# A change to a kernel

A Trainium2 kernel in Tile. Each change is traced through the code before it is run; then its result is given, and at the end why.

## The inputs

From the reference program:

~~~python
D_MODEL = 1024
BATCH = 1
SEQ = 512
DEPTH = 1
CHUNK = 64
LEFT_CHUNKS = 8
BAND = LEFT_CHUNKS + 1
N_HEADS = 16
HEAD_DIM = 64
D_ATTN = N_HEADS * HEAD_DIM
MAX_REL = 128
D_RNN = D_MODEL
N_RG_BLOCKS = 16
RG_BLOCK = D_RNN // N_RG_BLOCKS
CONV_W = 4
RG_C = 8.0
D_FF = ((8 * D_MODEL // 3 + 255) // 256) * 256
IN_COLS = 3 * D_ATTN + 2 * D_RNN + 2 * D_MODEL
EPS = 1e-6
NEG_INF = -1e30
kernel_name = "hybrid_chunked_attn_rglru_gated_block"
_drawn_inputs = setup_inputs
def setup_inputs(seed: int = 0) -> dict:
    key = jax.random.key(seed)
    ks = jax.random.split(key, 20)
    L = DEPTH
    def nrm(k, shape, fan_in):
        return jax.random.normal(k, shape, jnp.float32) * (fan_in ** -0.5)
    x = jax.random.normal(ks[0], (BATCH, SEQ, D_MODEL), jnp.float32)
    norm_mix_g = 1.0 + 0.05 * jax.random.normal(ks[1], (L, D_MODEL), jnp.float32)
    w_in = nrm(ks[2], (L, D_MODEL, IN_COLS), D_MODEL)
    b_merge = 0.01 * jax.random.normal(ks[3], (L, 2 * D_MODEL), jnp.float32)
    rel_table = 0.5 * jax.random.normal(ks[4], (L, N_HEADS, 2 * MAX_REL + 1), jnp.float32)
    w_attn_out = nrm(ks[5], (L, D_ATTN, D_MODEL), D_ATTN)
    conv_w = nrm(ks[6], (L, CONV_W, D_RNN), CONV_W)
    conv_b = 0.01 * jax.random.normal(ks[7], (L, D_RNN), jnp.float32)
    w_rg_r = nrm(ks[8], (L, N_RG_BLOCKS, RG_BLOCK, RG_BLOCK), RG_BLOCK)
    b_rg_r = 0.01 * jax.random.normal(ks[9], (L, D_RNN), jnp.float32)
    w_rg_i = nrm(ks[10], (L, N_RG_BLOCKS, RG_BLOCK, RG_BLOCK), RG_BLOCK)
    b_rg_i = 0.01 * jax.random.normal(ks[11], (L, D_RNN), jnp.float32)
    u = jax.random.uniform(ks[12], (L, D_RNN), jnp.float32, 0.9, 0.999)
    a0 = u ** (1.0 / RG_C)
    rg_lambda = jnp.log(a0) - jnp.log1p(-a0)
    w_rnn_out = nrm(ks[13], (L, D_RNN, D_MODEL), D_RNN)
    w_o = nrm(ks[14], (L, D_MODEL, D_MODEL), D_MODEL)
    norm_ffn_g = 1.0 + 0.05 * jax.random.normal(ks[15], (L, D_MODEL), jnp.float32)
    w_ffn_in = nrm(ks[16], (L, D_MODEL, 2 * D_FF), D_MODEL)
    w_ffn_out = nrm(ks[17], (L, D_FF, D_MODEL), D_FF)
    final_norm_g = 1.0 + 0.05 * jax.random.normal(ks[18], (D_MODEL,), jnp.float32)
    return {"x": x, "norm_mix_g": norm_mix_g, "w_in": w_in, "b_merge": b_merge,
            "rel_table": rel_table, "w_attn_out": w_attn_out, "conv_w": conv_w,
            "conv_b": conv_b, "w_rg_r": w_rg_r, "b_rg_r": b_rg_r, "w_rg_i": w_rg_i,
            "b_rg_i": b_rg_i, "rg_lambda": rg_lambda, "w_rnn_out": w_rnn_out, "w_o": w_o,
            "norm_ffn_g": norm_ffn_g, "w_ffn_in": w_ffn_in, "w_ffn_out": w_ffn_out,
            "final_norm_g": final_norm_g}
def setup_inputs(seed=0):
    import zlib
    import numpy as np
    out = dict(_drawn_inputs(seed))
    spreads = {}
    factors = {'norm_mix_g': 2.9,
     'b_merge': 25.827,
     'conv_b': 3.199,
     'b_rg_r': 38.212,
     'b_rg_i': 34.542,
     'norm_ffn_g': 4.39}
    for name, (base, spread) in spreads.items():
        noise = np.random.default_rng([zlib.crc32(name.encode()), seed]).standard_normal(out[name].shape)
        drawn = base * np.exp(spread * noise) if base else spread * noise
        out[name] = __import__('jax').numpy.asarray(drawn.astype(out[name].dtype))
    for name, factor in factors.items():
        out[name] = (out[name] * factor).astype(out[name].dtype)
    return out
~~~

## The kernel

This version passes the check below. Parts that the changes do not touch are left out, as marked.

~~~python
from contextlib import ExitStack
import concourse.bass as bass
import concourse.tile as tile
from concourse import mybir
from concourse._compat import with_exitstack
from concourse.masks import make_identity
F32 = mybir.dt.float32
F32R = mybir.dt.float32r
AF = mybir.ActivationFunctionType
ALU = mybir.AluOpType
PSUM = bass.MemoryType.PSUM
P = 128
D = 1024
S = 512
# ... lines 15 to 18 left out
DFF = 2816
FT = DFF // P
# ... lines 21 to 28 left out
CW = 256
N_PLAIN = 2
# ... lines 31 to 36 left out
def block_kernel(ctx: ExitStack, tc: tile.TileContext, x, norm_mix_g, w_in, b_merge, rel_table,
                 w_attn_out, conv_w, conv_b, w_rg_r, b_rg_r, w_rg_i, b_rg_i, rg_lambda,
                 w_rnn_out, w_o, norm_ffn_g, w_ffn_in, w_ffn_out, final_norm_g, out):
# ... lines 40 to 64 left out
    def mm3(o, sh, sl, mh, ml, start, stop, parts=False):
        pe.matmul(o, sh, mh, start=start, stop=False, skip_group_check=parts)
        pe.matmul(o, sh, ml, start=False, stop=False, skip_group_check=parts)
        pe.matmul(o, sl, mh, start=False, stop=stop, skip_group_check=parts)
    def split(hi, lo, src):
        act.activation(hi, src, AF.Copy)
        dve.tensor_sub(lo, src, f(hi))
    def split_pair(o, src):
        split(o[:, 0], o[:, 1], src)
    def cols(src, col, width=CW):
        return (src, col, width)
    chunks = []
    index = {}
    def plan(name, *parts, rows=0, kts=KT):
        index[name] = len(chunks)
        chunks.append((name, parts, rows, kts))
    for j in range(0, KT, 2):
        plan(f"xr{j}", cols(w_in, C_XR + j * P))
        plan(f"gr{j}", cols(w_in, C_GR + j * P))
        if j < 4:
            plan(f"ga{j}", cols(w_in, C_GA + j * P))
        plan(f"gb{j}", cols(w_in, C_GB + j * P))
    def plan_qk(pr):
        plan(f"qk{pr}", cols(w_in, C_Q + pr * P, P), cols(w_in, C_K + pr * P, P))
    v_groups = ((0, 3), (1, 2))
    v_kinds = ("w11", "t1", "t2", "w22", "t3", "w21", "t4")
    plan_qk(0)
    plan_qk(1)
    for j in range(0, KT, 2):
        plan(f"yb{j}", cols(w_rnn_out, j * P))
    for kind in v_kinds:
        plan(f"v_{kind}")
    for pr in range(2, HEADS // 2):
        plan_qk(pr)
    for j in (4, 6):
        plan(f"ga{j}", cols(w_in, C_GA + j * P))
    for j in range(0, KT, 2):
        plan(f"ya{j}", cols(w_attn_out, j * P))
    o_kinds = ("w11", "w21", "t1", "t2", "w22", "t3", "t4")
    for kind in o_kinds:
        plan(f"o_{kind}")
    f_units = [f"f{w}{n}" for n in range(3) for w in "gu"]
    f_first = ("w11", "w21", "t4", "t1", "t2", "w22", "t3")
    for unit in f_units:
        for kind in f_first if unit == f_units[0] else v_kinds:
            plan(f"{unit}_{kind}")
    plain, paired = list(range(N_PLAIN)), list(range(N_PLAIN, FT // 2))
    def plan_out(cc, i):
        plan(f"fo{cc}_{i}", cols(w_ffn_out, cc * S, S), rows=2 * i * P, kts=2)
    def plan_block(kind, i):
        plan(f"{kind}_{i}", rows=2 * i * P)
    for i in range(FT // 2):
        plan_out(0, i)
    for i in plain[:-2]:
        plan_out(1, i)
    for i in paired:
        plan_block("t12", i)
    for kind in ("t3b", "t4"):
        for i in paired:
            plan_block(kind, i)
    for i in plain[-2:]:
        plan_out(1, i)
    made = []
    whole, every = slice(0, CW), slice(0, S)
    raws = {}
    extra = {}
    def load(name, k):
        _, parts, rows, kts = chunks[index[name]]
        wide = sum(width for *_, width in parts)
        n = min(4 * CW // wide, kts - k)
        at = rows + k * P
        raw = out_raw_home(name) if name[:2] == "fo" else wp.tile([P, n, wide], F32, tag="raw", bufs=3, name=f"raw_{name}_{k}")
        to = 0
        for src, col, width in parts:
            sp.dma_start(out=raw[:, :, to:to + width],
                         in_=src[at:at + n * P, col:col + width].rearrange("(k p) e -> p k e", p=P))
            to += width
        raws[name, k] = raw
    barrier = ["o_w11"]
    spare = [None]
    out_count = [0]
    out_room = [None]
    raw_count = [0]
    def out_raw_home(name):
        n = raw_count[0] = raw_count[0] + (out_room[0] is not None)
        pl, bufs = (out_room[0], 1) if n % 4 == 2 else (wp, 3)
        return pl.tile([P, 2, S], F32, tag="raw", bufs=bufs, name=f"raw_{name}")
    def out_home(name):
        n = out_count[0] = out_count[0] + 1
        pl, bufs = (wp, 4) if n % 7 in (1, 2, 3, 4) else (out_room[0], 3)
        return pl.tile([P, 2, 2, S], F32R, tag="whl", bufs=bufs, name=f"whl_{name}")
    lows = []
# ... lines 157 to 165 stand in the diff
    for g in groups:
        for kind in ("t1", "t2", "t3", "t4"):
            t = dr.tile([P, len(g), S], F32, name=f"out_{kind}_{g[0]}")
            for n, i in enumerate(g):
                out_t[kind, i] = t, n
    def out_t_at(kind, i):
        t, n = out_t[kind, i]
        return t[:, n]
    def out_rows(g, kh, half):
        rows = w_ffn_out[2 * g[0] * P:2 * (g[-1] + 1) * P, half * S:half * S + S]
        return rows.rearrange("(i k p) n -> k p i n", k=2, p=P)[kh]
    def out_copy(kind, g):
        tc.keep_in_program_order(sp.dma_start(out=out_t[kind, g[0]][0][:], in_=out_rows(g, *{"t1": (0, 1), "t2": (1, 1), "t3": (1, 1), "t4": (1, 0)}[kind])))
    def out_add(kind, g, after=None):
        if after is not None:
            cell = cp.tile([P, NT], F32, tag="lsum", bufs=2, name=f"cell_{kind}_{g[0]}")
            tc.keep_in_program_order(pool.tensor_copy(cell[:, 0:1], after))
        what = {"t1": lambda: out_rows(g, 0, 0), "t3": lambda: out_rows(g, 0, 1),
                "t2": lambda: out_t["t1", g[0]][0][:], "t4": lambda: out_t["t2", g[0]][0][:]}[kind]()
        tc.keep_in_program_order(pool.dma_start(out=out_t[kind, g[0]][0][:], in_=what, accum_op=ALU.add, max_dma_last_dim=4096))
    copies = [(out_copy, kind, g) for kinds in (("t1", "t3"), ("t2",), ("t4",)) for g in groups for kind in kinds]
    adds = [(out_add, kind, g) for kinds in (("t1", "t3"), ("t2",), ("t4",)) for g in groups for kind in kinds]
    def step(todo, n=1, **more):
        for _ in range(min(n, len(todo))):
            what, *of = todo.pop(0)
            what(*of, **more)
    def out_sums(name, rows):
        kind, i = name.split("_")
        i = int(i)
        if kind == "t4":
            hl = spare[0].tile([P, 2, S], F32R, tag="act", bufs=13, name=f"whl_{name}")
        else:
            hl = out_home(name)
        if kind == "t4":
            if i not in t4_raw:
                raw = out_raw_home(name)
                for n, i_ in enumerate(paired[i - paired[0]:][:2]):
                    sp.dma_start(out=raw[:, n], in_=out_t_at("t4", i_))
                    t4_raw[i_] = raw[:, n]
            raw = t4_raw[i]
        else:
            raw = out_raw_home(name)
        if kind == "t12":
            sp.dma_start(out=raw[:, 0], in_=out_t_at("t1", i))
            sp.dma_start(out=raw[:, 1], in_=out_t_at("t2", i))
        elif kind == "t3b":
            sp.dma_start(out=raw[:, 0], in_=out_t_at("t3", i))
            sp.dma_start(out=raw[:, 1], in_=w_ffn_out[rows + P:rows + 2 * P, S:])
        else:
# ... lines 215 to 220 stand in the diff
    v_t1, v_t2 = [], []
    def v_raw(kind, kh, half, u):
        raw = wp.tile([P, 2, S], F32, tag="raw", bufs=3, name=f"raw_v_{kind}_{kh}{half}{u}")
        at = kh * S + u * CW
        for n, gr in enumerate(v_groups[half]):
            sp.dma_start(out=raw[:, :, n * CW:(n + 1) * CW],
                         in_=w_in[at:at + CW, C_V + gr * CW:C_V + (gr + 1) * CW].rearrange("(k p) e -> p k e", p=P))
        return raw[:]
    def v_weight_sums(u):
        b11, b12, b22 = v_raw("t", 0, 0, u), v_raw("t", 0, 1, u), v_raw("t", 1, 1, u)
        t1, t2 = (aw.tile([P, 2, S], F32, tag="v", bufs=4, name=f"v_t{n}_{u}")[:] for n in (1, 2))
        dve.tensor_sub(t1, b12, b11)
        dve.tensor_sub(t2, b22, t1)
        v_t1.append(t1)
        v_t2.append(t2)
    def v_weights(kind):
        hl = [wp.tile([P, 2, 2, S], F32R, tag="whl", bufs=4, name=f"whl_v_{kind}_{u}") for u in range(2)]
        for u in range(2):
            if kind == "t1":
                src = v_t1[u]
            elif kind in ("t2", "t4"):
                src = v_t2[u]
            elif kind == "t3":
                src = v_raw(kind, 0, 0, u)
                tc.keep_in_program_order(dve.tensor_sub(src, v_t2[u], src))
            else:
                src = v_raw(kind, int(kind[1]) - 1, int(kind[2]) - 1, u)
                if kind == "w21":
                    dve.tensor_sub(v_t2[u], src, v_t2[u])
            split(hl[u][:, 0], hl[u][:, 1], src)
        return lambda part, k: hl[k // 2][:, part, k % 2]
    kept_sums = {(w, n): dr.tile([2, P, D], F32, name=f"{w}_t{n}") for w, n in (("o", 1), ("o", 2), ("f", 1), ("f", 2), ("f", 3))}
    kept_parts = {(w, n): dr.tile([2, P, 2 * D], F32, name=f"{w}_hl{n}") for w, n in (("o", 3), ("o", 4), ("f", 4))}
    def kept_block(dst, w, kh, half, u):
        at = kh * S + u * CW
        sp.dma_start(out=dst, in_={"o": w_o, "f": w_ffn_in}[w][at:at + CW, half * S:half * S + S].rearrange("(k p) e -> p k e", p=P))
    def sums_kept(pl, w, u):
        tiles = [pl.tile([P, 2, S], F32R, tag=f"b{n}", name=f"{w}_b{n}_{u}")[:] for n in range(4)]
        b11, b12, b21, b22 = (f(b) for b in tiles)
        for n, b in enumerate((b11, b12, b21, b22)):
            kept_block(b, w, n // 2, n % 2, u)
        tc.keep_in_program_order(dve.tensor_sub(b12, b12, b11))
        dve.tensor_sub(b22, b22, b12)
        dve.tensor_sub(b11, b22, b11)
        dve.tensor_sub(b21, b21, b22)
        for n, b in ((1, b12), (2, b22), (3, b11)):
            if (w, n) in kept_sums:
                sp.dma_start(out=kept_sums[w, n][u], in_=b.rearrange("p k e -> p (k e)"))
        for n, hi, lo in ((3, tiles[1], tiles[0]), (4, tiles[3], tiles[2])):
            if (w, n) not in kept_parts:
                continue
            act.activation(hi, f(lo), AF.Copy)
            dve.tensor_sub(lo, f(lo), f(hi))
            for part, o in enumerate((hi, lo)):
                sp.dma_start(out=kept_parts[w, n][u][:, part * D:(part + 1) * D], in_=f(o).rearrange("p k e -> p (k e)"))
    o_room = []
    def kept_weights(w, kind):
        if (w, kind) == ("f", "t4"):
            hl = [[sums_room.tile([P, 2, S], F32R, tag=f"t{1 + u}{part}", bufs=1, name=f"whl_f_t4_{u}{part}") for part in range(2)]
                  for u in range(2)]
            for u in range(2):
                for part in range(2):
                    ins = sp.dma_start(out=f(hl[u][part][:]).rearrange("p k e -> p (k e)"), in_=kept_parts[w, 4][u][:, part * D:(part + 1) * D])
                    if u == part == 0:
                        tc.keep_in_program_order(ins)
            return lambda part, k: hl[k // 2][part][:, k % 2]
        pl, bufs = (o_room[0], 2) if w == "o" and kind in ("w11", "t2", "t4") else (wp, 4)
        hl = [pl.tile([P, 2, 2, S], F32R, tag="whl", bufs=bufs, name=f"whl_{w}_{kind}_{u}") for u in range(2)]
        for u in range(2):
            if kind[0] == "t" and (w, int(kind[1])) in kept_parts:
                sp.dma_start(out=f(hl[u][:]).rearrange("p a k e -> p (a k e)"), in_=kept_parts[w, int(kind[1])][u])
                continue
            raw = wp.tile([P, 2, S], F32, tag="raw", bufs=3, name=f"raw_{w}_{kind}_{u}")
            if kind[0] == "w":
                kept_block(raw[:], w, int(kind[1]) - 1, int(kind[2]) - 1, u)
            else:
                sp.dma_start(out=raw[:].rearrange("p k e -> p (k e)"), in_=kept_sums[w, int(kind[1])][u])
            split(hl[u][:, 0], hl[u][:, 1], raw[:])
        return lambda part, k: hl[k // 2][:, part, k % 2]
    f_sums, f_loads, room = {}, [0], []
    def f_side(unit):
        return S if unit[2] != "2" else (DFF - 4 * S) // 2
    def f_raw(unit, kind, kh, side, u):
        wide = f_side(unit)
        f_loads[0] += 1
        pl, bufs = (room[0], 1) if f_loads[0] % 4 == 0 and room else (wp, 3)
        raw = pl.tile([P, 2, S], F32, tag="raw", bufs=bufs, name=f"raw_{unit}_{kind}_{kh}{side}{u}")
        at, col = kh * S + u * CW, "gu".index(unit[1]) * DFF + int(unit[2]) * 2 * S + side * wide
        sp.dma_start(out=raw[:, :, 0:wide], in_=w_ffn_in[at:at + CW, col:col + wide].rearrange("(k p) e -> p k e", p=P))
        return raw[:, :, 0:wide]
    def f_sum(unit, n, u, a, b):
        t = f_sums[n, u] = sums_room.tile([P, 2, S], F32, tag=f"t{n}{u}", bufs=1, name=f"t{n}_{unit}_{u}")[:, :, 0:f_side(unit)]
        return dve.tensor_sub(t, a, b)
    def f_weights(unit, kind):
        hl = [wp.tile([P, 2, 2, S], F32R, tag="whl", bufs=4, name=f"whl_{unit}_{kind}_{u}")[:, :, :, 0:f_side(unit)]
              for u in range(2)]
        srcs = []
        for u in range(2):
            if kind in ("t1", "t4"):
                src = f_sums[1 if kind == "t1" else 2, u]
            elif kind == "t2":
                tc.keep_in_program_order(f_sum(unit, 2, u, f_raw(unit, kind, 1, 1, u), f_sums[1, u]))
                src = f_sums[2, u]
            elif kind == "t3":
                src = f_raw(unit, kind, 0, 0, u)
                tc.keep_in_program_order(dve.tensor_sub(src, f_sums[2, u], src))
            else:
                src = f_raw(unit, kind, int(kind[1]) - 1, int(kind[2]) - 1, u)
            if kind == "w11":
                tc.keep_in_program_order(f_sum(unit, 1, u, f_raw(unit, kind, 0, 1, u), src))
            if kind == "w21":
                dve.tensor_sub(f_sums[2, u], src, f_sums[2, u])
            if kind in ("w11", "w21"):
                split(hl[u][:, 0], hl[u][:, 1], src)
            else:
                srcs.append(src)
        for u, src in enumerate(srcs):
            split(hl[u][:, 0], hl[u][:, 1], src)
        return lambda part, k: hl[k // 2][:, part, k % 2]
    def prefetch(n):
        while len(made) < min(n, len(chunks), index.get(barrier[0], len(chunks))):
            name, parts, rows, kts = chunks[len(made)]
            if name[:2] == "v_":
                made.append(v_weights(name[2:]))
                continue
            if name[:2] == "o_" or name[:3] == f_units[0]:
                made.append(kept_weights(name[0], name.split("_")[1]))
                continue
            if name[:3] in f_units:
                made.append(f_weights(*name.split("_")))
                continue
            if not parts:
                made.append(out_sums(name, rows))
                continue
            tiles = []
            wide = sum(width for *_, width in parts)
            step = 4 * CW // wide
            for k in range(0, kts, step):
                n_ = min(step, kts - k)
                if name in extra:
                    hl = extra[name].tile([P, 2, n_, wide], F32R, tag="whl", bufs=4, name=f"whl_{name}_{k}")
                elif name[:2] == "fo":
                    hl = out_home(name)
                else:
                    hl = wp.tile([P, 2, n_, wide], F32R, tag="whl", bufs=4, name=f"whl_{name}_{k}")
# ... lines 366 to 373 stand in the diff
        prefetch(index[name] + 1 + ahead)
        if index[name] + 1 == len(made):
            low_parts()
        return made[index[name]]
    def project(o, whl, c, xs, lo=0, hi=S):
        n = len(xs)
        for k in range(n):
            at = slice(c * P, (c + 1) * P)
            mm3(o[:, lo:hi], whl(0, k, at), whl(1, k, at),
                xs[k][:, 0, lo:hi], xs[k][:, 1, lo:hi], k == 0, k == n - 1)
    xt = [nm.tile([P, D], F32, name=f"x{t}") for t in range(NT)]
    for t in range(2):
        sp.dma_start(out=xt[t][:], in_=x[t * P:(t + 1) * P, :])
    idle = tg_.tile([P, S], mybir.dt.bfloat16, tag="tg", name="idle")
    dve.memset(idle[:], 0.0)
    busy = ps.tile([P, S], F32, tag="mm", bufs=4, name="busy")
    for _ in range(16):
        pe.matmul(busy[:], idle[:, 0:P], idle[:], start=True, stop=True)
    gm_r = nm.tile([8, P], F32, name="gm_r")
    act.dma_start(out=gm_r[:], in_=norm_mix_g.rearrange("(t p) -> t p", p=P))
    ident = cp.tile([P, P], F32, name="ident")
    make_identity(nc, ident[:])
    eps_t = cp.tile([P, 1], F32, name="eps_t")
    dve.memset(eps_t[:], EPS)
    warm = cp.tile([P, 1], F32, name="warm")
    act.activation(warm[:], eps_t[:], AF.Sqrt)
    load("xr0", 0)
    load("xr0", 4)
    for t in range(2, NT):
        sp.dma_start(out=xt[t][:], in_=x[t * P:(t + 1) * P, :])
    load("gr0", 0)
    wrg_raw = nm.tile([P, 8, 2, 64], F32, name="wrg_raw")
    for n, w in enumerate((w_rg_r, w_rg_i)):
        pairs = w.rearrange("(t two) d e -> two d t e", two=2)
        sp.dma_start(out=wrg_raw[0:64, :, n, :], in_=pairs[0])
        sp.dma_start(out=wrg_raw[64:128, :, 1 - n, :], in_=pairs[1])
    vr = nm.tile([NV, P], F32, name="vr")
    pool.dma_start(out=vr[V_CW:V_CW + 32, :], in_=conv_w.rearrange("w (t p) -> (w t) p", p=P))
    for at, vec, n in ((V_CB, conv_b, 8), (V_BR, b_rg_r, 8), (V_LAM, rg_lambda, 8), (V_BM, b_merge, 16),
                       (V_GF, norm_ffn_g, 8)):
        pool.dma_start(out=vr[at:at + n, :], in_=vec.rearrange("(t p) -> t p", p=P))
    for n in range(2):
        pool.dma_start(out=vr[V_BI:V_BI + 8, (1 - n) * 64:(1 - n) * 64 + 64],
                       in_=b_rg_i.rearrange("(t two p) -> two t p", two=2, p=64)[n])
    tab = nm.tile([HEADS, 2 * MAXREL + 1], F32, name="tab")
    act.dma_start(out=tab[:], in_=rel_table)
    def rstd(ssq, name):
        sd = cp.tile([P, 1], F32, tag="sd", bufs=4, name=f"sd_{name}")
        act.activation(sd[:], ssq, AF.Sqrt, bias=eps_t[:], scale=1.0 / D)
        rs = cp.tile([P, 1], F32, tag="rs", bufs=4, name=f"rs_{name}")
        dve.reciprocal(rs[:], sd[:])
        return rs
    def norm_half(pl, src, ssq, g, dst, half, name, whole_of, then=None, between=None, order=(0, 2, 4, 6), banks=None):
        xs = []
        for i in range(2):
            t = 2 * half + i
            rs = rstd(ssq[t], f"{name}{t}")
            xsc = pl.tile([P, D], F32, tag="xs", bufs=2, name=f"xs_{name}{t}")
            dve.tensor_scalar(xsc[:], src[t][:], rs[:, 0:1], None, ALU.mult)
            xs.append(xsc)
        if then:
            act.activation(warm[:], rs[:], then)
        for jp in order:
            if between:
                between(jp)
            pts = (banks(jp) if banks else
                   [ps.tile([P, 256], F32, tag=tag, bufs=2, name=f"pt_{name}{half}_{jp + j}") for j, tag in enumerate("ts")])
            pts = [pt[:, 0:256] for pt in pts]
            for i in range(2):
                for j in range(2):
                    pe.transpose(pts[j][:, i * P:(i + 1) * P], xs[i][:, (jp + j) * P:(jp + j + 1) * P], ident[:])
            parted = dst(jp, 0, half) is not None
            if parted:
                for j in range(2):
                    act.activation(dst(jp + j, 0, half), pts[j], AF.Identity, scale=g[:, jp + j:jp + j + 1])
                for j in range(2):
                    dve.scalar_tensor_tensor(dst(jp + j, 1, half), pts[j], g[:, jp + j:jp + j + 1],
                                             f(dst(jp + j, 0, half)), ALU.mult, ALU.subtract)
            for j in range(2):
                act.activation(whole_of(jp + j, half), pts[j], AF.Identity, scale=g[:, jp + j:jp + j + 1])
# ... lines 454 to 469 left out
    def softplus_neg():
# ... lines 471 to 474 left out
        act.activation(e[:], al[:], AF.Exp, scale=-1.0)
        e2 = cp.tile([P, 8], F32, name="sp_e2")
        dve.tensor_scalar(e2[:], e[:], 2.0, None, ALU.add)
# ... lines 478 to 484 left out
        pool.tensor_scalar(poly[:], s2[:], 1.0 / 17, 1.0 / 15, ALU.mult, ALU.add)
        for c in (13, 11, 9, 7, 5, 3):
            pool.tensor_mul(poly[:], poly[:], s2[:])
            pool.tensor_scalar(poly[:], poly[:], 1.0 / c, None, ALU.add)
        pool.tensor_mul(poly[:], poly[:], s2[:])
        pool.tensor_scalar(poly[:], poly[:], 1.0, None, ALU.add)
# ... lines 491 to 503 left out
    def rstds(half):
# ... lines 505 to 510 left out
        act.activation(sd[:, 0:1], q[:, 0:1], AF.Sqrt, bias=eps_t[:], scale=1.0 / D)
# ... lines 512 to 515 left out
        dve.tensor_tensor_reduce(junk[:, high], b[:, high], b[:, high], 1.0, 0.0, ALU.mult, ALU.add, q[:, 2:3])
        dve.tensor_scalar(q[:, 3:4], q[:, 2:3], 1.0 / D, EPS, ALU.mult, ALU.add)
        act.activation(sd[:, 1:2], q[:, 1:2], AF.Sqrt, bias=q[:, 3:4], scale=1.0 / D)
        return sd, rs
    def scaled_rows(half, i, xs, rs, at, eng=None):
        dst, src = xs[i][:, at], xt[2 * half + i][:, at]
        if eng is act:
            act.activation(dst, src, AF.Copy, scale=rs[:, i:i + 1])
# ... lines 524 to 535 left out
    def turned(half, xs, jp):
# ... lines 537 to 540 left out
        for j in range(2):
            act.activation(part_of(jp + j, 0, half), pts[j][:], AF.Identity, scale=gm[:, jp + j:jp + j + 1])
# ... lines 543 to 545 left out
    def part_of(k, part, half):
        return xnT[k][:, part, half * 256:half * 256 + 256]
    def chunk_in_parts(name):
        tiles = [wp.tile([P, 2, 4, CW], F32R, tag="whl", bufs=4, name=f"whl_{name}_{k}") for k in (0, 4)]
        def part(k, n, eng):
# ... lines 551 to 553 left out
            hi, lo, src = tiles[k // 4][:, 0, at], tiles[k // 4][:, 1, at], raws[name, k - k % 4][:, at]
            act.activation(hi, src, AF.Copy)
            eng.tensor_sub(lo, src, f(hi))
# ... lines 557 to 559 left out
        return part
# ... lines 561 to 572 left out
    def gate_weights():
        raw = wrg_raw[:].rearrange("p t a e -> p t (a e)")
        act.activation(wrg[:, 0], raw, AF.Copy)
        pool.tensor_sub(wrg[:, 1], raw, f(wrg[:, 0]))
# ... lines 577 to 614 left out
        src = ext_d[h:h + 1, 0:S]
# ... lines 616 to 623 left out
    def conv_in(j, po_xr):
        xc = rw.tile([P, S], F32, tag="xc", name=f"xc{j}")
        tap = vc[:, V_CW + 24 + j:V_CW + 25 + j]
        act.activation(xc[:], po_xr[:], AF.Identity, bias=vc[:, V_CB + j:V_CB + j + 1], scale=tap)
        return xc
    def conv_taps(j, po_xr, xc):
        for d in range(1, 4):
            at = V_CW + 8 * (3 - d) + j
            dve.scalar_tensor_tensor(xc[:, d:S], po_xr[:, 0:S - d], vc[:, at:at + 1], xc[:, d:S], ALU.mult, ALU.add)
    def conv_out(j, xc):
        xch = rw2.tile([P, 2, S], F32R, tag="xch", name=f"xch{j}")
        act.activation(xch[:, 0], xc[:], AF.Copy)
# ... lines 636 to 641 left out
    def gelu_in(j, po_gr):
        g = rw.tile([P, S], F32, tag="g", name=f"g{j}")
        act.activation(g[:], po_gr[:], AF.Square, scale=(GELU_C * GELU_A) ** 0.5)
        dve.scalar_tensor_tensor(g[:], g[:], GELU_C, po_gr[:], ALU.add, ALU.mult)
        return g
    def gelu_out(g, po_gr):
        act.activation(g[:], g[:], AF.Tanh)
        dve.scalar_tensor_tensor(g[:], g[:], 1.0, po_gr[:], ALU.add, ALU.mult)
# ... lines 650 to 653 left out
    def rnn_gate_products(j, xch, tag):
        pos = [ps.tile([P, S], F32, tag=tag, bufs=4 if tag == "mm" else 2, name=f"rg{j}_{n}") for n in range(2)]
        for n, (wp_, xp) in enumerate(((0, 0), (1, 0), (0, 1))):
            for po, rows in zip(pos, (slice(0, HD), slice(HD, P))):
                ins = pe.matmul(po[:], wrg[rows, wp_, j], xch[rows, xp], start=n == 0, stop=n == 2)
# ... lines 659 to 661 left out
    def rnn_gates(j, xc, pos, g):
        gates = []
        for n in range(2):
            gt = rw.tile([P, S], F32, tag=f"gt{n}", bufs=(2, 3)[n], name=f"gt{j}_{n}")
            for blk, po in enumerate(pos):
                at = (blk + n) % 2 * HD
                act.activation(gt[blk * HD:blk * HD + HD], po[at:at + HD], AF.Tanh,
                               bias=hb[at:at + HD, 8 * n + j:8 * n + j + 1], scale=0.5)
# ... lines 670 to 674 left out
        act.activation(u, tr[:], AF.Tanh, bias=sp2[:, j:j + 1], scale=sp2[:, j:j + 1])
        act.activation(tr[:], tr[:], AF.Exp, bias=spm4[:, j:j + 1], scale=spm4[:, j:j + 1])
        dve.scalar_tensor_tensor(u, tr[:], 1.0, u, ALU.add, ALU.mult)
        a = rw.tile([P, S], F32, tag="a", bufs=3, name=f"a{j}")
        pool.tensor_scalar(a[:], u, -1.0, 1.0, ALU.mult, ALU.add)
        dve.scalar_tensor_tensor(u, u, 2.0, u, ALU.subtract, ALU.mult)
        dve.scalar_tensor_tensor(ti[:], ti[:], 1.0, xc[:], ALU.add, ALU.mult)
        return j, u, a, ti, g
    def rnn_scan(j, u, a, ti, g):
        dve.scalar_tensor_tensor(ti[:], ti[:], 0.5, u, ALU.mult, ALU.mult)
        dve.tensor_tensor_scan(u, a[:], ti[:], 0.0, ALU.mult, ALU.add)
# ... lines 686 to 689 left out
        act.activation(o[:, 0], u, AF.Copy)
# ... lines 691 to 695 left out
    def gates_of(j):
# ... lines 697 to 700 left out
        act.activation(u_pairs[-1][:], u_pairs[-1][:], AF.Sqrt, scale=-1.0)
# ... lines 702 to 721 left out
    def gate(w, j):
        po = tile_of(f"g{'ab'[w]}{j - j % 2}", j % 2, "t" if j < 2 and w == 0 else "mm")
        act.activation((ta, zB)[w][j], po[:], AF.Tanh, bias=hb[:, 16 + 8 * w + j:17 + 8 * w + j], scale=0.5)
# ... lines 725 to 768 left out
    def q_tile(pr):
# ... lines 770 to 772 left out
        for e in range(2):
            own, other = halves(e)
            src = backwards(po[own, :])
            act.activation(blocks(q[own, e]), src, AF.Copy, scale=0.125)
            dve.scalar_tensor_tensor(blocks(q[other, e]), src, 0.125, blocks(f(q[own, e])), ALU.mult, ALU.subtract)
        qk[pr] = [q]
    def k_tile(pr):
# ... lines 780 to 783 left out
        for e in range(2):
            own, other = halves(e)
            act.activation(kh[own, e], po[own, :], AF.Copy)
            dve.tensor_sub(kl[own, e], po[own, :], f(kh[own, e]))
            act.activation(kh[other, e], po[own, :], AF.Copy)
# ... lines 789 to 799 left out
    def x_block(half, kh, part):
        return xn_all[:, 4 * kh:4 * kh + 4, part, half * 256:half * 256 + 256]
    def x_sums():
        s, s3 = (zp.tile([P, 4, 256], F32, tag="late", bufs=2, name=f"v_s{n}")[:] for n in (1, 3))
        out = {}
        def parted(key, src):
            pl, tag = (aw, "v") if key == "s4" else (aw2, "pt")
            hi, lo = (pl.tile([P, 4, 256], F32R, tag=tag, bufs=4, name=f"v_{key}{n}") for n in "hl")
            split(hi[:], lo[:], src)
            out[key] = hi, lo
# ... lines 810 to 814 left out
        add, sub = dve.tensor_add, dve.tensor_sub
        chain(s, (add, x_block(1, 0, 0), x_block(1, 1, 0)), (add, x_block(1, 0, 1)), (add, x_block(1, 1, 1)))
# ... lines 817 to 819 left out
        chain(s3, (sub, x_block(0, 0, 0), x_block(1, 0, 0)), (add, x_block(0, 0, 1)), (sub, x_block(1, 0, 1)))
        chain(s, (sub, x_block(0, 1, 0), s), (add, x_block(0, 1, 1)))
# ... lines 822 to 832 left out
    def v_all(sums):
# ... lines 834 to 836 left out
        def product(banks, kind, rows, start):
            w = weights(f"v_{kind}")
            for a in range(2):
                for k in range(4):
                    if isinstance(rows, str):
                        hi, lo = (o[:, k, a * P:(a + 1) * P] for o in out[rows])
                    else:
                        hi, lo = (x_block(*rows, part)[:, k, a * P:(a + 1) * P] for part in range(2))
                    mm3(banks[a][:], hi, lo, w(0, k), w(1, k), start and k == 0, k == 3, parts=True)
        def keep(o, banks):
            for a in range(2):
                act.activation(o[:, a], banks[a][:], AF.Copy)
        def given(half, side, src):
            for a in range(2):
                for n, gr in enumerate(v_groups[side]):
                    v = vs[gr][2 * half + a]
                    split(v[:, :, 0::3], v[:, :, 1:3], src(a)[:, n * CW:(n + 1) * CW].rearrange("p (a b d) -> p a b d", a=2, b=2))
# ... lines 854 to 864 left out
        product(z_, "t1", "s1", True)
        keep(z1, z_)
        parted("s4", s)
        product(x_, "t2", "s2", False)
# ... lines 869 to 872 left out
        product(x_, "t3", "s3", False)
# ... lines 874 to 880 left out
    def scores(h):
# ... lines 882 to 897 left out
        for qb in range(NT):
# ... lines 899 to 901 left out
            dve.tensor_tensor_reduce(prob[qb][:], scs[qb][:, 0:w], bias[:, S - w:S], -1.0, 3e38, ALU.add, ALU.min, nmax[:, qb:qb + 1])
            act.activation(prob[qb][:], prob[qb][:], AF.Exp, bias=nmax[:, qb:qb + 1], scale=-1.0, accum_out=lsum[:, qb:qb + 1])
# ... lines 904 to 908 left out
    def transposed(h, prob):
        pp = [aw2.tile([P, 2, S], F32R, tag="pt", bufs=4, name=f"pp{h}_{i}") for i in range(3)]
        for i, kbs in enumerate(((0,), (1,), (2, 3))):
# ... lines 912 to 917 left out
            split(pp[i][:, 0, 0:n], pp[i][:, 1, 0:n], pt[:, 0:n])
# ... lines 919 to 922 left out
    def weigh(h, pp):
# ... lines 924 to 929 left out
        for kb in range(NT):
            i, lo, n = ((0, 0, 512), (1, 0, 384), (2, 0, 256), (2, 256, 128))[kb]
            st = vs[pr // 2][kb][:, pr % 2, 2 * e:2 * e + 2].rearrange("p a d -> p (a d)")
            for part in range(2):
                pe.matmul(po[:, S - n:S], st, pp[i][:, part, lo:lo + n], start=kb == 0 and part == 0, stop=kb == NT - 1 and part == 1)
        act.activation(acc[own, :], po[other, :], AF.Copy)
        dve.tensor_add(acc[own, :], po[own, :], acc[own, :])
        if e == 1:
# ... lines 938 to 940 left out
            split(blocks(o[:, 0]), blocks(o[:, 1]), backwards(acc[:]))
# ... lines 942 to 952 left out
    for j in range(KT):
# ... lines 954 to 959 left out
        dve.scalar_tensor_tensor(zB[j], zB[j], 1.0, po[:], ALU.add, ALU.mult)
# ... lines 961 to 980 left out
    for j in range(KT):
        py = mm_tile(f"po_ya{j}")
        project(py, weights(f"ya{j - j % 2}", 2 if j >= 4 else 1), j % 2, aT)
        dve.scalar_tensor_tensor(ta[j], ta[j], 1.0, py[:], ALU.add, ALU.mult)
        dve.tensor_add(ta[j], ta[j], zB[j])
        at = low_ if j < 4 else every
        split(mT[j][:, 0, at], mT[j][:, 1, at], ta[j][:, at])
        step(adds, j < 10 - len(ADDS_AT), after=f(mT[j][:, 0, 0:1]))
        if j < 4:
            s3 = tg_.tile([P, 256], F32, tag="tg", name=f"ms3_{j}")
            dve.tensor_sub(s3[:], ta[j][:, low_], ta[j][:, high_])
            split(msT[j][:, 0, high_], msT[j][:, 1, high_], s3[:])
        else:
# ... lines 994 to 998 left out
            split(msT[i][:, 0, low_], msT[i][:, 1, low_], ta[i][:, low_])
# ... lines 1000 to 1013 left out
    def hn_at(k, part, half):
        return bl[k // 4, half][:, part, k % 4] if (k // 4, half) in bl else None
# ... lines 1016 to 1019 left out
    def o_product(banks, kind, rows, start):
        w = weights(f"o_{kind}", 2)
        src, kh, half = m_rows[rows]
        for a in range(2):
            toks = slice(half * 256 + a * P, half * 256 + (a + 1) * P)
            for k in range(4):
                mm3(banks[a][:], src[:, 4 * kh + k, 0, toks], src[:, 4 * kh + k, 1, toks], w(0, k), w(1, k),
                    start and k == 0, k == 3, parts=True)
    def o_add(banks, half, cc, last=False):
        for a in range(2):
            t = 2 * half + a
            hs = ht[t][:, cc * S:(cc + 1) * S]
            ins = dve.scalar_tensor_tensor(hs, banks[a][:], 0.5, hs, ALU.mult, ALU.add)
# ... lines 1033 to 1037 left out
    def o_rows(half):
        for a in range(2):
            t = 2 * half + a
            q = cp.tile([P, 1], F32, tag="ssq", bufs=4, name=f"hsq{t}")
            dve.tensor_reduce(q[:], q2[t][:], mybir.AxisListType.X, ALU.add)
# ... lines 1043 to 1056 left out
    o_product(oz, "t1", "s1", True)
    o_add(oz, 1, 1)
    tc.keep_in_program_order(act.activation(warm[:], eps_t[:], AF.Sqrt))
    o_product(ox, "t2", "s2", False)
# ... lines 1061 to 1064 left out
    o_product(ox, "t3", "s3", False)
# ... lines 1066 to 1079 left out
    f_rows = {"w11": (0, 0), "w21": (1, 0), "t4": (1, 1), "t1": "s1", "t2": "s2", "w22": "s4", "t3": "s3"}
    def f_product(banks, unit, kind, start, ahead=1, of=(0, 1), ks=range(4)):
        w = weights(f"{unit}_{kind}", ahead)
        rows = f_rows[kind]
        src = bt[rows] if isinstance(rows, str) else bl[rows]
        for a in of:
            at = slice(a * P, (a + 1) * P)
            for k in ks:
                mm3(banks[a], src[:, 0, k, at], src[:, 1, k, at], w(0, k), w(1, k), start and k == 0, k == 3, parts=True)
# ... lines 1089 to 1093 left out
    def kept(o, banks):
        for a in range(2):
            act.activation(o[a], banks[a], AF.Copy)
# ... lines 1097 to 1109 left out
    def turns_of(n, sg):
        def turn(side, i):
# ... lines 1112 to 1115 left out
            act.activation(act_tile(j // 2)[:, j % 2], pt[:], AF.Copy)
# ... lines 1117 to 1119 left out
        for _ in range(min(n, len(turns))):
# ... lines 1121 to 1144 left out
    def x_sum(n, op, in0, in1):
        for i in range(2):
# ... lines 1147 to 1149 left out
            split(bt[n][:, 0, 2 * i:2 * i + 2], bt[n][:, 1, 2 * i:2 * i + 2], own_half(n, i))
# ... lines 1151 to 1160 left out
    f_product(fz, "fg0", "t1", True)
    kept(z1, fz)
    f_product(fx, "fg0", "t2", False)
# ... lines 1164 to 1166 left out
    f_product(fx, "fg0", "t3", False)
# ... lines 1168 to 1170 left out
    def split_act(i):
        o = act2[i]
        if i == 0:
            hi = acp.tile([P, 2, S], F32R, tag="act", bufs=13, name=f"act_hi{i}")
        else:
            hi = sums_room.tile([P, 2, S], F32R, tag=("t10", "t11", "t20", "t21")[i - 1], bufs=1, name=f"act_hi{i}")
        lo = acp.tile([P, 2, S], F32R, tag="act", bufs=13, name=f"act_lo{i}")
        act.activation(hi[:], o[:], AF.Copy)
        (dve if i > 2 else pool).tensor_sub(lo[:], o[:], f(hi[:]))
        for c in range(2):
            actT[2 * i + c] = (hi[:, c], lo[:, c])
# ... lines 1182 to 1184 left out
    for unit in f_units[1:]:
# ... lines 1186 to 1198 left out
        after = {"w11": x1[0][:, 0:1], "t1": z1[0][:, 0:1], "t2": x2[0][:, 0:1], "w22": sg[0, 1][:, 0:1]}
# ... lines 1200 to 1203 left out
        f_product(fz, unit, "t1", True)
        kept(z1, fz)
        spare_work("t1")
        turn()
        f_product(fx, unit, "t2", False)
        kept(x2, fx)
        spare_work("t2")
# ... lines 1211 to 1219 left out
        f_product(fx, unit, "t3", False)
# ... lines 1221 to 1240 left out
    def a_first(i):
        o, left[i] = act2[i], pair_tile(i, "left")
        split(left[i][:, :, 0], left[i][:, :, 1], o[:, :, 0:256])
    def a_sums(i):
# ... lines 1245 to 1251 left out
        split(right_[i][:, :, 0], right_[i][:, :, 1], s[:])
    def a_second(i):
        split(left[i][:, :, 0], left[i][:, :, 1], act2[i][:, :, 0:256])
    def a_last(i):
        split(right_[i][:, 0, 0], right_[i][:, 0, 1], act2[i][:, 1, 256:])
    def out_pair(o, t, i, w, start=False, at=every):
        for c in range(2):
            toks = slice(t * P, (t + 1) * P)
            mm3(o, actT[2 * i + c][0][:, toks], actT[2 * i + c][1][:, toks], w(0, c, at), w(1, c, at),
                start and c == 0, False, parts=True)
    def out_block(o, lhs, which, a, w, k, start, at=every):
        toks = slice(a * P, (a + 1) * P)
        mm3(o, lhs[:, which, 0, toks], lhs[:, which, 1, toks], w(0, k, at), w(1, k, at), start, False, parts=True)
    def h_add(cc, t, po, at=every, less=False):
        hs = ht[t][:, cc * S + at.start:cc * S + at.stop]
        (dve.tensor_sub if less else dve.tensor_add)(hs, *((hs, po) if less else (po, hs)))
    def h_sum(cc, t, po, i, at=every):
# ... lines 1269 to 1273 left out
    def h_scale(cc, t, at=every):
# ... lines 1275 to 1278 left out
    parts = {}
    def out_norm(t, i):
        part = cp.tile([P, 1], F32, tag="part", bufs=5, name=f"part{t}_{i}")
        dve.tensor_scalar(part[:], osq[t][:, i:i + 1], 1.0 / D, parts[t][:, 0:1] if i else EPS, ALU.mult, ALU.add)
        parts[t] = part
    def h_norm(t, i):
        o = scaled[t]
        sd = cp.tile([P, 1], F32, tag="sd", bufs=4, name=f"osd{t}")
        act.activation(sd[:], osq[t][:, i:i + 1], AF.Sqrt, bias=parts[t][:], scale=1.0 / D)
        rs = cp.tile([P, 1], F32, tag="rs", bufs=4, name=f"ors{t}")
        dve.reciprocal(rs[:], sd[:])
        act.activation(o[:, 0:384], o[:, 0:384], AF.Copy, scale=rs[:, 0:1])
# ... lines 1291 to 1296 left out
        for _ in range(min(n, len(todo))):
            todo.pop(0)()
    with tc.manual_schedule(engines={mybir.EngineType.PE, mybir.EngineType.DVE, mybir.EngineType.Activation}):
        po = [bank("mm", f"po_out0_{t}") for t in range(NT)]
        firsts = [lambda i=i: a_first(i) for i in paired]
        sums = [lambda i=i: a_sums(i) for i in paired]
        for i in plain:
            w = weights(f"fo0_{i}", 2 + 2 * (i == plain[-1]))
# ... lines 1305 to 1322 left out
        last_pairs = paired[-3:]
        def two_sided(one, two, then=None):
            held_ = []
            for n, i in enumerate(paired):
# ... lines 1327 to 1336 left out
        def p_one(n, i):
            pw[i] = weights(f"fo0_{i}", 4 if n < 4 else 2)
# ... lines 1339 to 1343 left out
            if i == paired[-1]:
# ... lines 1345 to 1362 left out
        todo = [lambda i=i: a_second(i) for i in paired]
        qq = [bank("t", f"q_out{a}") for a in range(2)]
        def t_one(n, i):
            spread(sums, 1)
            pw[i] = weights(f"t12_{i}", min(4, len(paired) - 1 - n))
            for a in range(2):
                out_block(pq[a][:], right_[i], 0, a, pw[i], 1, False)
            if i == paired[-1]:
                for a in range(2):
                    h_add(1, a, pq[a][:], less=True)
                weights(f"t3b_{paired[1]}", 0)
# ... lines 1374 to 1380 left out
        weights(f"t3b_{paired[-1]}", 0)
        if plain[:-2]:
            h_add(1, 3, po[3][:, CW:S], slice(CW, S))
        for i in paired:
            a_last(i)
        weights(f"t4_{paired[3]}", 0)
        g_fin = acp.tile([P, D], F32, tag="act", bufs=13, name="g_fin")
        pool.dma_start(out=g_fin[:], in_=final_norm_g.partition_broadcast(P))
        ws = [weights(f"t3b_{i}", 0) for i in paired]
        pairs_ = list(zip(ws, paired))
        for some in (pairs_[:-6], pairs_[-6:]):
# ... lines 1392 to 1394 left out
            if some is not pairs_ and len(some) == 6:
                for a in range(2):
                    h_add(1, 2 + a, pq[a][:], less=True)
                weights(f"t4_{paired[-1]}", 0)
# ... lines 1399 to 1405 left out
        for a in range(2):
            for i in paired:
# ... lines 1408 to 1412 left out
    with tc.manual_schedule(engines={mybir.EngineType.PE, mybir.EngineType.DVE}):
        pieces = [*((t, every) for t in range(3)), (3, slice(0, CW)), (3, slice(CW, S))]
        last = bank("t", "po_last")
        for n, (t, at) in enumerate(pieces):
# ... lines 1417 to 1431 left out
_INS = ["x", "norm_mix_g", "w_in", "b_merge", "rel_table", "w_attn_out", "conv_w", "conv_b", "w_rg_r", "b_rg_r",
        "w_rg_i", "b_rg_i", "rg_lambda", "w_rnn_out", "w_o", "norm_ffn_g", "w_ffn_in", "w_ffn_out", "final_norm_g"]
# ... lines 1434 to 1450 left out
~~~

## The check

Each version is built for the chip and then run in the instruction-level simulator with its race detector on. The run must end, and the outputs must be finite and agree with the reference within bounds. A version can fail by a data race, a semaphore race, a deadlock, NaN or inf, wrong values, a read of memory that it has not written, or a refusal by the build. The simulator fills memory that was never written with NaN and refuses most reads of bytes that still belong to an earlier tile. Tile gives a tile its slot at its first write; tiles of one tag take their slots in the order in which the code first writes them, while other ready work may be reordered; a deadlock over slots is found when the kernel is built.

## Change 1, to the kernel above

~~~diff
--- before.py
+++ after.py
@@ -157,9 +157,15 @@
     def high_first(hi, lo, src):
         act.activation(hi, src, AF.Copy)
         lows.append(lambda: dve.tensor_sub(lo, src, f(hi)))
+    def split_added(hi, lo, src, whence):
+        act.activation(hi, src, AF.Copy)
+        act.activation(lo, src, AF.Copy, scale=-1.0)
+        for n, block in whence:
+            pool.dma_start(out=lo[:, n], in_=block, accum_op=ALU.add, max_dma_last_dim=4096)
     def low_parts(n=0):
         while len(lows) > n:
             lows.pop(0)()
+    added = [f"t12_{i}" for i in paired[1:]] + [f"fo0_{i}" for i in paired[3::2]] + [f"t3b_{i}" for i in paired[2:5]]
     t4_raw = {}
     groups = [paired[n:n + GROUP] for n in range(0, len(paired), GROUP)]
     out_t = {}
@@ -215,6 +221,11 @@
             low_parts()
             high_first(hl[:, 0], hl[:, 1], raw)
             return lambda part, k, at=every: hl[:, part, at]
+        if name in added:
+            low_parts()
+            split_added(hl[:, 0], hl[:, 1], raw[:], [(n, out_t_at(k_, i)) for n, k_ in enumerate(("t1", "t2"))] if kind == "t12" else
+                        [(0, out_t_at("t3", i)), (1, w_ffn_out[rows + P:rows + 2 * P, S:])])
+            return lambda part, k, at=every: hl[:, part, k, at]
         low_parts()
         high_first(hl[:, 0], hl[:, 1], raw[:])
         return lambda part, k, at=every: hl[:, part, k, at]
@@ -366,8 +377,13 @@
                 if (name, k) not in raws:
                     load(name, k)
                 raw = raws.pop((name, k))
-                low_parts()
-                split(hl[:, 0], hl[:, 1], raw[:])
+                if name in added:
+                    low_parts()
+                    (src_, col, _), = parts
+                    split_added(hl[:, 0], hl[:, 1], raw[:], [(n, src_[rows + n * P:rows + n * P + P, col:col + S]) for n in range(2)])
+                else:
+                    low_parts()
+                    split(hl[:, 0], hl[:, 1], raw[:])
                 tiles.append(hl)
             made.append(lambda part, k, at, tiles=tiles, step=step: tiles[k // step][:, part, k % step, at])
     def weights(name, ahead=1):
~~~

### Trace

1. The diff, hunk by hunk.
- Hunk 1: new helper `split_added(hi, lo, src, whence)`: two ScalarE copies from `src` into `hi` and `lo`, then one accumulating GpSimd DMA per block into `lo[:, n]`. New list `added` of chunk names.
- Hunk 2: in `out_sums`, the t12 and t3b names in `added` use `split_added` on `hl` (`[P, 2, 2, S]`, F32R, tag `whl`, from `out_home`) and `raw` (`[P, 2, S]`, F32, tag `raw`). DMA sources are DRAM `out_t` tiles and `w_ffn_out`.
- Hunk 3: in `prefetch`, the fo0 names in `added` do the same, with two row blocks of `w_ffn_out` as sources. No PSUM bank, pool or `bufs` value changes.

2. Which names are in `added`? `FT = 2816 // 128 = 22`, so `FT // 2 = 11`, `plain = [0, 1]`, `paired = [2..10]`.
- `paired[1:]` gives t12_3 to t12_10, eight chunks.
- `paired[3::2]` gives fo0_5, fo0_7, fo0_9.
- `paired[2:5]` gives t3b_4, t3b_5, t3b_6.
All 14 are planned by `plan_out(0, i)` and `plan_block`. `added` is bound in the kernel body before any `prefetch` call, so the closures find it. The new path runs 14 times with 2 DMAs each, 28 DMAs. Plan order puts fo0_5 first.

3. Indices in hunk 3. For fo0_5: `rows = 2*5*128 = 1280`, `kts = 2`, `wide = 512`, `step = 1024 // 512 = 2`, so one trip with `k = 0`, `n_ = 2`. `parts` holds one triple `(w_ffn_out, 0, 512)`, so the unpacking `(src_, col, _), = parts` works. `load` puts rows 1280..1535 in `raw`, with `raw[:, n]` holding rows 1280+128n onward. The DMA blocks are rows 1280..1407 and 1408..1535, columns 0..511: the same data. For fo0_7 the rows are 1792..2047, for fo0_9 2304..2559, below 2816. `lo[:, n]` is `[128, 512]`, matching each block.

4. Indices in hunk 2. For t12_3, `raw[:, 0]` comes from `out_t_at("t1", 3)` and `raw[:, 1]` from `out_t_at("t2", 3)`; `whence` lists the same pair in the same order. t12_10 follows the same pattern. For t3b_4, `rows = 1024`: `out_t_at("t3", 4)` and `w_ffn_out[1152:1280, 512:]`, identical to the loads. For t3b_6 the rows are 1664..1791. The t4 kind returns in the `else` branch before the new test. Sources and destinations pair up correctly.

5. Who writes the DRAM bytes before the new reads? `out_copy` and then `out_add` write `out_t[kind, g[0]]`. Each new DMA that reads an `out_t` tile is traced after the `sp.dma_start` into `raw` that reads the same tile in the same call, so it has the same writers ahead of it. Tile records read-after-write dependencies from the access history of `dr` tiles, and that gives the new read its wait on the last `out_add`.

6. Ordering on `lo`. ScalarE writes all of `lo`, two DMAs read and rewrite `lo[:, 0]` and `lo[:, 1]`, and `mm3` reads it through `w(1, k, at)`. Could the accumulate overlap another access? The Trainium skill, DMA: Bandwidth & Descriptors, warns that an accumulating DMA loses writes landing beside it unless the earlier access is waited for. Here all three accesses name the tile `hl`, so Tile places semaphores between them, and the two DMAs touch disjoint 2048-byte runs per partition. No race follows.

7. Waits removed and neighbours. The VectorE `tensor_sub(lo, src, f(hi))` goes, with its wait on `hi` and its read of `raw`. The `raw` slot is now released by the second ScalarE copy. `low_parts()` still flushes pending closures from t12_2 or t3b_3, and nothing is appended to `lows`. On ScalarE the added neighbour is a second Copy from the same `src` into another half of `hl`, with no read of the first result. On the GpSimd queue the neighbours are earlier `out_add` DMAs and the `g_fin` load. GpSimd is not in the `manual_schedule` engine set. Can `g_fin`, waiting for an `act` slot, block the t3b adds? `weights(f"t3b_{paired[-1]}", 0)` traces all t3b adds before the `g_fin` line; the scheduler's final queue order is not visible in the code. The first write of each `hl` is still the `hi` copy, so slot order within tag `whl` is unchanged and no cycle appears.

8. Legality of the operands. `lo` is F32R and each source is F32. The same skill page states that a float32r destination always makes the DMA a cast, and that cast and accumulate both require the GpSimd queue. `pool.dma_start` is that queue, so each feature alone is allowed. The existing `out_add` accumulates F32 into F32 in DRAM, and `kept_weights` writes its F32R tiles by DMA only through the `f(...)` view; the new DMA uses no such view. Whether cast and accumulate may be combined in one DMA, the Trainium skill does not say. This point stays open as a possible refusal. The activation with `AF.Copy` and an immediate `scale` into an F32R tile has the form of `scale=0.125` in `q_tile`, SBUF to SBUF on ScalarE, which is within what that engine takes.

9. The value of `lo`. Let R be the conversion on a write to F32R. The old path gave `hi = R(w)` and `lo = R(w - hi)`. The new path gives `hi = R(w)`, then `lo = R(-w)`, then `lo = R(R(-w) + w)`. The second copy reads `src`, not `hi`, so is `lo` zero? Only if R is the identity, and then `hi = w` and the old `lo` was zero too. If R drops low bits symmetrically in sign, `R(-w) = -hi`, and the add gives `w - hi`, exact in fp32 since the two are close. How float32r rounds, the Trainium skill does not say.

10. The bad case for values: the DMA converts the source before adding. Then `lo = R(w) - R(w) = 0` if the two conversions agree, and `mm3`'s product with the low weight part vanishes for 14 chunks of the output projection. The result stays finite but carries the error of R on those weights. The bound of the check is not printed. An add at fp32 with conversion on the write gives the old `lo` bit for bit. No path gives NaN, since ScalarE writes every byte of `lo` before the accumulate reads it.

11. Weighing. Names, indices, DRAM writers, slot order and semaphores all close. No fault is certain from the printed lines. Two remain possible: first a build refusal of the casting accumulate into an F32R tile, then a lost low part giving wrong values. The riskiest new access is `pool.dma_start(out=lo[:, n], in_=block, accum_op=ALU.add, ...)`. It is closed for ordering and initial contents by `act.activation(lo, src, AF.Copy, scale=-1.0)` on the same tile, and for engine choice by the GpSimd queue. The forecast is a pass, held with moderate confidence.

Verdict before the run: it passes the check (chance of passing: 57 in 100).

### Result

The version passed the check.

## Why change 1 passed

A near version read memory that it had not written, or went out of bounds:

~~~text
RuntimeError: Attempt to read data for sbuf tensor whl_t12_2_7123 (id: 887) accessed memory that's potentially conflicting with
  - whl_fo0_4_6931 (line 155, id: 860)
~~~

From that version to this one:

~~~diff
--- before.py
+++ after.py
@@ -223,4 +223,5 @@
             return lambda part, k, at=every: hl[:, part, at]
         if name in added:
+            low_parts()
             split_added(hl[:, 0], hl[:, 1], raw[:], [(n, out_t_at(k_, i)) for n, k_ in enumerate(("t1", "t2"))] if kind == "t12" else
                         [(0, out_t_at("t3", i)), (1, w_ffn_out[rows + P:rows + 2 * P, S:])])
@@ -378,4 +379,5 @@
                 raw = raws.pop((name, k))
                 if name in added:
+                    low_parts()
                     (src_, col, _), = parts
                     split_added(hl[:, 0], hl[:, 1], raw[:], [(n, src_[rows + n * P:rows + n * P + P, col:col + S]) for n in range(2)])
~~~

The rule comes from the code. `high_first` writes only `hi` and parks the `lo` write in `lows`. That write is traced at the next `low_parts()`, which must come before `mm3` reads `w(1, k, at)`.

`t12_2` is not in `added`, so it parks its `tensor_sub`; `t12_3` to `t12_10` all take the new branch. `weights` flushes only when `index[name] + 1 == len(made)`, and `t_one` asks for `t12_2` with `ahead` 4, so that test fails. The `low_parts()` under `if name in added:` in `out_sums` supplies the flush when `t12_3` is made. Before the change, the `low_parts()` ahead of `high_first` did this.

The near version returns from that branch unflushed, so the low half of `whl_t12_2` is read before its write. The message does not name the reader; it is likely `out_block`. The slot count agrees: `out_home` numbers `fo0_4`, `fo0_5`, `fo0_6` and `t12_2` as 5, 6, 7 and 12 (if no `fo0` chunk is in `extra`, whose entries are not printed), the first four tiles for `out_room[0]` with 3 buffers. `t12_2` thus follows `fo0_4`, the tile named in the message.

The `lo` path holds because ScalarE writes all of `lo` before the DMAs add to it, from GpSimd, the queue that the Trainium skill, DMA: Bandwidth & Descriptors, requires for cast and accumulate. On a chip: not run.

The trace in hindsight. The forecast was right. Step 7 held the deciding line, the flush of `t12_2`, but never tested it against `weights`; step 11 ranked the DMA riskiest.

Step 7's "or t3b_3" is false on the printed lines for the call in the new branch: `weights(f"t3b_{paired[1]}", 0)` makes `t3b_3` last and flushes it before `t3b_4` exists. The counts in steps 2 to 4 recount correctly.

The result settles step 8: the build accepts the casting accumulate. Step 8's precedent is loose: the copy in `q_tile` reads `po`, a name that the printed code uses for PSUM tiles, so it is not shown to be SBUF to SBUF. Step 10 is settled only as values within bounds in the simulator; whether `lo` equals the old one is not shown. Step 9 assumed sign-symmetric rounding. Step 5 rested on left-out lines that run `copies` and any `adds` beyond the one printed `step(adds, ...)` call.

To carry over. When a change adds an early-return branch beside code that defers writes in a list such as `lows`, find the last item parked before the branch and check that a flush is traced before that tile's first reader, with the real look-ahead values.
